# A change to a kernel

A Trainium2 kernel in Tile. Each change is traced through the code before it is run; then its result is given, and at the end why.

## The inputs

From the reference program:

~~~python
D_MODEL = 1024
BATCH = 1
SEQ = 512
DEPTH = 2
N_EVEN = (DEPTH + 1) // 2
N_ODD = DEPTH // 2
POOL_DIM = D_MODEL // 2
POOL_WINDOWS = (2, 4, 8, 16)
N_POOL_GROUPS = len(POOL_WINDOWS)
POOL_GROUP_DIM = POOL_DIM // N_POOL_GROUPS
MLA_HEADS = 8
QK_NOPE_DIM = 64
QK_ROPE_DIM = 32
QK_DIM = QK_NOPE_DIM + QK_ROPE_DIM
V_HEAD_DIM = 64
Q_LORA_RANK = 256
KV_LORA_RANK = 128
ROPE_BASE = 10000.0
Q_BLOCK = 128
EVEN_IN_DIM = POOL_DIM + Q_LORA_RANK + KV_LORA_RANK + QK_ROPE_DIM
EVEN_MIX_DIM = POOL_DIM + MLA_HEADS * V_HEAD_DIM
LRU_WIDTH = D_MODEL
LRU_HEADS = 4
LRU_HEAD_DIM = LRU_WIDTH // LRU_HEADS
CONV_WIDTH = 4
LRU_C = 8.0
MEM_TOKENS = 256
MEM_HEADS = 4
MEM_HEAD_DIM = D_MODEL // MEM_HEADS
D_FF = -(-8 * D_MODEL // (3 * 256)) * 256
RMS_EPS = 1e-6
NEG_INF = -1e30
kernel_name = "hybrid_pool_mla_rglru_memxattn"
~~~

The reference program's inputs, by name, type and shape:

~~~text
x: float32 [1, 512, 1024]
mem: float32 [1, 256, 1024]
positions: int32 [1, 512]
ev_norm: float32 [1, 1024]
ev_w_in: float32 [1, 1024, 928]
ev_pool_w: float32 [1, 4, 128, 128]
ev_pool_scale: float32 [1, 512]
ev_q_norm: float32 [1, 256]
ev_w_q_up: float32 [1, 256, 768]
ev_kv_norm: float32 [1, 128]
ev_w_kv_up: float32 [1, 128, 1024]
ev_w_out: float32 [1, 1024, 1024]
od_norm: float32 [1, 1024]
od_w_in: float32 [1, 1024, 2048]
od_conv_w: float32 [1, 4, 1024]
od_conv_b: float32 [1, 1024]
od_w_rgate: float32 [1, 4, 256, 256]
od_b_rgate: float32 [1, 1024]
od_w_igate: float32 [1, 4, 256, 256]
od_b_igate: float32 [1, 1024]
od_lambda: float32 [1, 1024]
od_w_out: float32 [1, 1024, 1024]
xa_norm_x: float32 [2, 1024]
xa_norm_mem: float32 [2, 1024]
xa_w_q: float32 [2, 1024, 1024]
xa_w_kv: float32 [2, 1024, 2048]
xa_w_o: float32 [2, 1024, 1024]
ffn_norm: float32 [2, 1024]
ffn_w_gate_up: float32 [2, 1024, 5632]
ffn_w_down: float32 [2, 2816, 1024]
final_norm: float32 [1024]
~~~

## The kernel

This version passes the check below.

~~~python
import math
from contextlib import ExitStack
import concourse.bass as bass
import concourse.tile as tile
from concourse import mybir
from concourse.masks import make_causal_mask, make_identity
from concourse._compat import with_exitstack
F32 = mybir.dt.float32
F32R = mybir.dt.float32r
BF16 = mybir.dt.bfloat16
I32 = mybir.dt.int32
AF = mybir.ActivationFunctionType
ALU = mybir.AluOpType
AX = mybir.AxisListType
PSUM = bass.MemoryType.PSUM
P = 128
T = 512
D = 1024
KD = D // P
NT = T // P
MEM = 256
NMT = MEM // P
HEADS = 8
QKD = 96
NOPE = 64
ROPE = 32
VD = 64
XHEADS = 4
XHD = 256
DFF = 2816
NF = DFF // P
FFN_PARTS = (8, 8, 6)
WARM = 12
EPS = 1e-6
PADW = 16
WINDOWS = (2, 4, 8, 16)
BANKS = {"mm": 2, "att": 2, "s": 2, "tr": 2}
VEC = {}
_off = 0
for _n, _w in (
    ("ev_norm", 8), ("ev_pool_scale", 4), ("ev_q_norm", 2), ("ev_kv_norm", 1),
    ("od_norm", 8), ("od_conv_w", 32), ("od_conv_b", 8), ("od_b_rgate", 8),
    ("od_b_igate", 8), ("od_lambda", 8), ("xa_norm_x", 16), ("xa_norm_mem", 16),
    ("ffn_norm", 16), ("final_norm", 8),
):
    VEC[_n] = _off
    _off += _w
NVEC = _off
CONST_INVF = 0
CONST_HALFPI = 1
CONST_CNT = 2
NCONST = CONST_CNT + len(WINDOWS) * PADW
TWO_PI_1 = 6.28125
TWO_PI_2 = 0.0019350051879882812
TWO_PI_3 = 3.019813448190689e-07
TWO_PI_4 = 1.0253376606378076e-11
class Weights:
    def __init__(self, kern, ap, name, parts=None, low=None):
        self.kern, self.ap, self.name = kern, ap, name
        self.low = low or kern.nc.vector
        self.pools = parts or (kern.wraw, kern.whi, kern.wlo)
        self.n, _, self.F = ap.shape
        self.group = max(1, 1024 // self.F)
        self.raw = {}
        self.parts = {}
    def get(self, i):
        if i in self.parts:
            return self.parts[i]
        k, nc, F = self.kern, self.kern.nc, self.F
        g = i // self.group
        if g not in self.raw:
            lo = g * self.group
            cnt = min(self.group, self.n - lo)
            raw = self.pools[0].tile([P, self.group, F], F32, name=f"{self.name}_raw{g}", tag="wraw")
            nc.sync.dma_start(raw[:, :cnt, :], self.ap[lo:lo + cnt].rearrange("n p f -> p n f"))
            self.raw[g] = raw
        src = self.raw[g][:, i % self.group, :]
        hi = self.pools[1].tile([P, F], F32R, name=f"{self.name}_h{i}", tag="whi")
        lo = self.pools[2].tile([P, F], F32R, name=f"{self.name}_l{i}", tag="wlo")
        nc.scalar.copy(hi, src)
        self.low.tensor_sub(lo, src, hi[:, :].bitcast(F32))
        self.parts[i] = (hi, lo)
        return hi, lo
class Trunk:
    def __init__(self, ctx, tc, ins, out):
        self.ctx, self.tc, self.nc, self.ins, self.out = ctx, tc, tc.nc, ins, out
        pool = lambda name, bufs=1, **kw: ctx.enter_context(tc.tile_pool(name=name, bufs=bufs, **kw))
        self.cst = pool("cst")
        self.xp = pool("xp")
        self.kfp = pool("kfp")
        self.wraw = pool("wraw", 2)
        self.whi = pool("whi", 3)
        self.wlo = pool("wlo", 3)
        self.inp = pool("inp", 4)
        self.actp = pool("act", 16)
        self.tp = pool("tmp", 2)
        self.rp = pool("rp", 1)
        self.sm = pool("sm", 12)
        self.psum = pool("psum", 2, space=PSUM)
        self.uid = 0
        self.flip = 0
    def nm(self, s):
        self.uid += 1
        return f"{s}_{self.uid}"
    def pair(self, side, n=T):
        return tuple(self.actp.tile([P, n], F32R, name=self.nm(f"act{side}"), tag=f"act{side}") for _ in range(2))
    def tmp(self, tag="t0", n=T, dt=F32):
        return self.tp.tile([P, n], dt, name=self.nm(tag), tag=tag)
    def small(self, n=4, tag="sm", bufs=12):
        return self.sm.tile([P, n], F32, name=self.nm(tag), tag=tag, bufs=bufs)
    def bank(self, tag="mm"):
        if tag == "any":
            self.flip ^= 1
            tag = ("mm", "att")[self.flip]
        return self.psum.tile([P, T], F32, name=self.nm(tag), tag=tag, bufs=BANKS[tag])
    def vec(self, name, c=0, n=1):
        o = VEC[name] + c
        return self.vecs[:, o:o + n]
    def split(self, src, hi, lo, scale=None):
        nc = self.nc
        if scale is None:
            nc.scalar.copy(hi, src)
            nc.vector.tensor_sub(lo, src, hi.bitcast(F32))
        else:
            nc.scalar.activation(hi, src, AF.Copy, scale=scale)
            nc.vector.scalar_tensor_tensor(lo, src, scale, hi.bitcast(F32), op0=ALU.mult, op1=ALU.subtract)
    def mm3(self, out, terms):
        nc = self.nc
        last = len(terms) - 1
        for i, (wh, wl, xh, xl) in enumerate(terms):
            nc.tensor.matmul(out, wh, xh, start=i == 0, stop=False)
            nc.tensor.matmul(out, wh, xl, start=False, stop=False)
            nc.tensor.matmul(out, wl, xh, start=False, stop=i == last)
    def rstd_cols(self, *sums, inner=None, bank="tr"):
        nc = self.nc
        ps = self.bank(bank)
        n = sum(s[2] for s in sums)
        v, y, w, r = (self.small(8) for _ in range(4))
        o = 0
        for ssq, dim, nt, _ in sums:
            terms = ssq if isinstance(ssq, tuple) else (ssq,)
            for t in range(nt):
                for i, a in enumerate(terms):
                    nc.tensor.matmul(ps[:, o + t:o + t + 1], a[:, t * P:(t + 1) * P], self.ones[:, 0:1],
                                     start=i == 0, stop=i == len(terms) - 1)
            o += nt
        o = 0
        if inner is not None:
            sq = self.small(8)
            nc.vector.tensor_mul(sq[:, :inner.shape[-1]], inner, inner)
        for _, dim, nt, _ in sums:
            if inner is None:
                nc.vector.tensor_scalar(v[:, o:o + nt], ps[:, o:o + nt], 1.0 / dim, EPS, op0=ALU.mult, op1=ALU.add)
            else:
                nc.vector.scalar_tensor_tensor(v[:, o:o + nt], ps[:, o:o + nt], 1.0 / dim, sq[:, :nt],
                                               op0=ALU.mult, op1=ALU.mult)
            o += nt
        if inner is not None:
            nc.vector.tensor_scalar(v[:, :n], v[:, :n], EPS, None, op0=ALU.add)
        nc.gpsimd.tensor_tensor(y[:, :n], v[:, :n], self.mhalf[:, :n], op=ALU.pow)
        nc.vector.tensor_mul(w[:, :n], y[:, :n], y[:, :n])
        nc.vector.tensor_mul(w[:, :n], w[:, :n], v[:, :n])
        nc.vector.tensor_scalar(w[:, :n], w[:, :n], -0.5, 1.5, op0=ALU.mult, op1=ALU.add)
        nc.vector.tensor_mul(r[:, :n], y[:, :n], w[:, :n])
        res, o = [], 0
        for _, _, nt, scale in sums:
            if inner is not None:
                nc.vector.scalar_tensor_tensor(r[:, o:o + nt], r[:, o:o + nt], scale or 1.0, inner,
                                               op0=ALU.mult, op1=ALU.mult)
            elif scale is not None:
                nc.vector.tensor_scalar(r[:, o:o + nt], r[:, o:o + nt], scale, None, op0=ALU.mult)
            res.append(r[:, o:o + nt])
            o += nt
        return res
    def bcast(self, cols, nt=NT, bank="tr"):
        nc = self.nc
        diag = self.tmp("t2", nt * P)
        for t in range(nt):
            nc.vector.tensor_scalar(diag[:, t * P:(t + 1) * P], self.ident, cols[:, t:t + 1], None, op0=ALU.mult)
        ps = self.bank(bank)
        nc.tensor.matmul(ps[:, :nt * P], self.ones, diag[:, :nt * P], start=True, stop=True)
        return ps
    def norm_row(self, ssq, dim):
        ps = self.bcast(self.rstd_cols((ssq, dim, NT, None))[0])
        R = self.rp.tile([P, T], F32, name=self.nm("R"), tag="R")
        self.nc.scalar.copy(R, ps)
        return R
    def add_square(self, ssq, src, first):
        nc = self.nc
        n = src.shape[-1]
        if first:
            nc.scalar.activation(ssq[:, :n], src, AF.Square)
        else:
            sq = self.tmp("t2", n)
            nc.scalar.activation(sq[:, :n], src, AF.Square)
            nc.gpsimd.tensor_add(ssq[:, :n], ssq[:, :n], sq[:, :n])
    def new_ssq(self):
        return self.rp.tile([P, T], F32, name=self.nm("ssq"), tag="ssq")
    def next_norm(self, side, gain, off):
        return {"side": side, "gain": gain, "off": off, "ssq": self.new_ssq(), "xg": []}
    def feed(self, nxt, m, x=None):
        x = self.x[m] if x is None else x
        if nxt["gain"] is not None:
            h, l = self.pair(nxt["side"])
            self.split(x, h, l, scale=self.vec(nxt["gain"], nxt["off"] + m))
            nxt["xg"].append((h, l))
        self.add_square(nxt["ssq"], x, m == 0)
    def linear(self, W, blk, xs, off=0, bank="mm"):
        h, l = W.get(blk)
        ps = self.bank(bank)
        self.mm3(ps, [(h[:, off + k * P:off + (k + 1) * P], l[:, off + k * P:off + (k + 1) * P], xh, xl)
                      for k, (xh, xl) in enumerate(xs)])
        return ps
    def residual(self, m, ps, nxt=None, src=None):
        self.nc.vector.tensor_add(self.x[m], ps, self.x[m] if src is None else src)
        if nxt is not None:
            self.feed(nxt, m)
    def out_proj(self, W, ys, nxt, base=0, bank="mm", first=False):
        for m in range(KD):
            src = self.load_x(m) if first else None
            self.residual(m, self.linear(W, base + m, ys, bank=bank), nxt, src)
    def setup(self):
        nc, ins = self.nc, self.ins
        c = self.cst
        self.vecs = c.tile([P, NVEC], F32, name="vecs", tag="vecs")
        nc.scalar.dma_start(self.vecs, ins["vecs"])
        self.ones = c.tile([P, P], F32, name="ones", tag="ones")
        nc.gpsimd.memset(self.ones, 1.0)
        warm = self.bank("tr")
        for _ in range(WARM):
            nc.tensor.matmul(warm[:, :P], self.ones, self.ones, start=True, stop=True)
        self.Rmem = None
        nxt = self.next_norm(0, "ev_norm", 0)
        self.Win = Weights(self, ins["ev_w_in"], "evin")
        for m in range(KD):
            xt = self.actp.tile([P, T], F32, name=self.nm("xin"), tag="act1")
            nc.sync.dma_start(xt, ins["xT"][m * P:(m + 1) * P, :])
            self.feed(nxt, m, xt)
            if m in (0, 2, 4, 6):
                self.Win.get(m // 2)
        self.ident = c.tile([P, P], F32, name="ident", tag="ident")
        make_identity(nc, self.ident)
        self.mhalf = c.tile([P, 8], F32, name="mhalf", tag="mhalf")
        nc.gpsimd.memset(self.mhalf, -0.5)
        self.identb = c.tile([P, P], BF16, name="identb", tag="identb")
        make_identity(nc, self.identb)
        self.maskb = c.tile([P, P], BF16, name="maskb", tag="maskb")
        make_causal_mask(nc, self.maskb, mask_val=-1e30)
        self.kc = c.tile([P, NCONST], F32, name="kc", tag="kc")
        nc.scalar.dma_start(self.kc, ins["consts"])
        return nxt
    def load_x(self, m):
        xt = self.inp.tile([P, T + PADW], F32, name=self.nm("xin"), tag="in")[:, :T]
        self.nc.sync.dma_start(xt, self.ins["xT"][m * P:(m + 1) * P, :])
        return xt
    def mem_load(self, keys):
        if keys:
            self.keys = self.kfp.tile([P, KD, MEM], F32, name=self.nm("keys"), tag="keys")
            tiles = [self.keys[:, m:m + 2, :] for m in range(0, KD, 2)]
        else:
            tiles = [self.inp.tile([P, 2, MEM], F32, name=self.nm("mem"), tag="in") for _ in range(KD // 2)]
        for i, t in enumerate(tiles):
            self.nc.sync.dma_start(t, self.ins["memT"][i * 2 * P:(i + 1) * 2 * P, :].rearrange("(m p) t -> p m t", p=P))
        return [t[:, i, :] for t in tiles for i in range(2)]
    def mem_gained(self, layer, pool, tag, keys=True):
        nc = self.nc
        mem = self.mem_load(keys)
        mg = pool.tile([P, 2, KD, MEM], F32R, name=self.nm("mg"), tag=tag)
        if self.Rmem is None:
            ssq = self.new_ssq()
            for m in range(KD):
                self.add_square(ssq, mem[m], m == 0)
            ps = self.bcast(self.rstd_cols((ssq, D, NMT, None), bank="mm")[0], NMT, bank="mm")
            self.Rmem = self.cst.tile([P, MEM], F32, name="Rmem", tag="Rmem")
            nc.scalar.copy(self.Rmem, ps[:, :MEM])
        res = []
        for m in range(KD):
            nc.gpsimd.tensor_mul(mem[m], mem[m], self.Rmem)
            self.split(mem[m], mg[:, 0, m, :], mg[:, 1, m, :], scale=self.vec("xa_norm_mem", layer * KD + m))
            res.append((mg[:, 0, m, :], mg[:, 1, m, :]))
        return res
    def mem_keys(self, layer, mg, m0, m1, low=None):
        if m0 == 0:
            self.Wk = Weights(self, self.ins["xa_w_k"], f"xk{layer}", low=low)
        Wk = self.Wk
        for m in range(m0, m1):
            wh, wl = Wk.get(layer * KD + m)
            ps = self.bank("mm")
            self.mm3(ps[:, :MEM], [(wh[:, k * P:(k + 1) * P], wl[:, k * P:(k + 1) * P], *mg[k]) for k in range(KD)])
            self.nc.scalar.copy(self.keys[:, m, :], ps[:, :MEM])
    def rope_table(self, pool, C):
        nc, v = self.nc, self.nc.vector
        CH = P // (ROPE // 2)
        W = T // CH
        nc.gpsimd.memset(C[:NOPE, :], 1.0)
        def tl(name, dt=F32):
            return pool.tile([P, W], dt, name=name, tag=name)
        pi, r, q, qh, ql, tail = tl("rp_i", I32), tl("rp_r"), tl("rp_q"), tl("rp_h", F32R), tl("rp_l"), tl("rp_t")
        nc.scalar.dma_start(pi, self.ins["pos_chunks"])
        v.tensor_copy(r, pi)
        v.tensor_scalar(r, r, self.kc[:, CONST_INVF:CONST_INVF + 1], None, op0=ALU.mult)
        def sub(dst, mult, piece):
            v.scalar_tensor_tensor(dst, mult, -piece, dst, op0=ALU.mult, op1=ALU.add)
        inv = 1.0 / (2.0 * math.pi)
        big = 1.5 * 2.0 ** 33
        v.tensor_scalar(q, r, inv, big, op0=ALU.mult, op1=ALU.add)
        v.tensor_scalar(q, q, big, None, op0=ALU.subtract)
        v.tensor_copy(qh, q)
        qhf = qh[:, :].bitcast(F32)
        v.tensor_sub(ql, q, qhf)
        sub(r, qhf, TWO_PI_1)
        sub(r, ql, TWO_PI_1)
        sub(r, qhf, TWO_PI_2)
        sub(r, ql, TWO_PI_2)
        v.tensor_scalar(tail, qhf, -TWO_PI_3, None, op0=ALU.mult)
        sub(tail, ql, TWO_PI_3)
        sub(tail, q, TWO_PI_4)
        big = 1.5 * 2.0 ** 23
        v.tensor_scalar(q, r, inv, big, op0=ALU.mult, op1=ALU.add)
        v.tensor_scalar(q, q, big, None, op0=ALU.subtract)
        sub(r, q, TWO_PI_1)
        sub(r, q, TWO_PI_2)
        sub(tail, q, TWO_PI_3)
        sub(tail, q, TWO_PI_4)
        v.tensor_add(r, r, tail)
        lim = 3.1415925
        v.tensor_scalar(r, r, lim, -lim, op0=ALU.min, op1=ALU.max)
        cos, sin, neg = tl("rp_c"), tl("rp_s"), tl("rp_n")
        nc.scalar.activation(q, r, AF.Abs)
        nc.scalar.activation(cos, q, AF.Sin, scale=-1.0, bias=self.kc[:, CONST_HALFPI:CONST_HALFPI + 1])
        nc.scalar.activation(sin, r, AF.Sin)
        nc.scalar.activation(neg, r, AF.Sin, scale=-1.0)
        for i, src in enumerate((cos, cos, neg, sin)):
            dst = C[NOPE + i * 16:NOPE + (i + 1) * 16, :]
            nc.scalar.dma_start(dst.rearrange("f (c t) -> f c t", c=CH), src[:, :])
    def even(self, nrm, nxt_spec):
        nc, ins, tc = self.nc, self.ins, self.tc
        xg, YS = nrm["xg"], nrm["side"]
        QS = 1 - YS
        Win = self.Win
        with ExitStack() as ctx:
            pool = ctx.enter_context(tc.tile_pool(name="ev", bufs=1))
            def ptile(name, n=T, dt=F32R):
                return pool.tile([P, n], dt, name=name, tag=name)
            C = ptile("ropeC", dt=F32)
            with tc.tile_pool(name="rope", bufs=1) as rope:
                self.rope_table(rope, C)
            pt = ctx.enter_context(tc.tile_pool(name="evpt", bufs=2))
            wsm = [ctx.enter_context(tc.tile_pool(name=f"evw{i}", bufs=1)) for i in "rhl"]
            z = [self.linear(Win, m, xg, bank="any") for m in range(4)]
            rx, = self.rstd_cols((nrm["ssq"], D, NT, None))
            R = self.rp.tile([P, T], F32, name=self.nm("R"), tag="R")
            nc.scalar.copy(R, self.bcast(rx))
            sq = [self.tmp(t) for t in ("t0", "t0", "t1")]
            cq = []
            for m in range(2):
                nc.scalar.activation(sq[m], z[m], AF.Square)
                h, l = ptile(f"cqh{m}"), ptile(f"cql{m}")
                self.split(z[m], h, l, scale=self.vec("ev_q_norm", m))
                cq.append((h, l))
            nc.scalar.activation(sq[2], z[2], AF.Square)
            rq, rk = self.rstd_cols(((sq[0], sq[1]), 256, NT, QKD ** -0.5), (sq[2], P, NT, None), inner=rx)
            Rk = self.tmp("t1")
            nc.scalar.copy(Rk, self.bcast(rk))
            ck = self.tmp("t0")
            nc.vector.scalar_tensor_tensor(ck, z[2], self.vec("ev_kv_norm"), Rk, op0=ALU.mult, op1=ALU.mult)
            ckh, ckl = ptile("ckh"), ptile("ckl")
            self.split(ck, ckh, ckl)
            cs, sw, rr = slice(NOPE, NOPE + ROPE), slice(NOPE + ROPE, P), slice(NOPE, P)
            kr = self.tmp("t0")
            nc.vector.tensor_mul(kr[rr], z[3][rr], R[rr])
            ta, tb = self.tmp("t1"), self.tmp("t1")
            nc.vector.tensor_mul(ta[rr], kr[rr], C[rr])
            nc.vector.tensor_mul(tb[cs], kr[sw], C[sw])
            nc.vector.tensor_mul(tb[sw], kr[cs], C[cs])
            nc.vector.tensor_add(ta[rr], ta[rr], tb[rr])
            qst = [[self.pair(QS) for _ in range(2)] for _ in range(2)]
            kst = [[self.pair(QS) for _ in range(2)] for _ in range(2)]
            krh, krl = kst[0][0]
            self.split(ta[rr], krh[rr], krl[rr])
            for kh, kl in (kst[0][1], *kst[1]):
                nc.scalar.copy(kh[rr], krh[rr].bitcast(F32))
                nc.vector.tensor_copy(kl[rr], krl[rr])
            CQ = C
            nc.vector.tensor_mul(CQ, self.bcast(rq), C)
            def u_tile(g):
                ps = self.linear(Win, 4 + g, xg)
                u = self.inp.tile([P, T + PADW], F32, name=self.nm("pu"), tag="in")
                nc.gpsimd.memset(u[:, :PADW], 0.0)
                nc.vector.tensor_mul(u[:, PADW:], ps, R)
                return u
            def pool_tile(g, u):
                s, start = u, 0
                for e in range(g + 1):
                    w = 1 << e
                    d = self.tmp("t1", T + PADW)
                    a = start + w
                    nc.gpsimd.tensor_add(d[:, a:], s[:, a:], s[:, a - w:T + PADW - w])
                    s, start = d, a
                hd = self.small(PADW, "hd", 2)
                o = CONST_CNT + g * PADW
                nc.vector.tensor_mul(hd, s[:, PADW:2 * PADW], self.kc[:, o:o + PADW])
                pooled = s[:, PADW:]
                nc.vector.scalar_tensor_tensor(pooled, pooled, 1.0 / WINDOWS[g], u[:, PADW:],
                                               op0=ALU.mult, op1=ALU.subtract)
                nc.vector.tensor_sub(pooled[:, :PADW], hd, u[:, PADW:2 * PADW])
                ph, pl = (pt.tile([P, T], F32R, name=self.nm("pp"), tag=f"pp{i}", bufs=1) for i in "hl")
                self.split(pooled, ph, pl)
                ps = self.bank("mm")
                o = slice(g * P, (g + 1) * P)
                self.mm3(ps, [(wph[:, o], wpl[:, o], ph, pl)])
                y = self.pair(YS)
                self.split(ps, *y, scale=self.vec("ev_pool_scale", g))
                y_pool.append(y)
            Wqkv = Weights(self, ins["ev_qkv"], "evqkv", wsm)
            KO, VO = 4 * P, 5 * P
            def q_head(h, wh, wl):
                o = (h % 2) * 2 * P
                ps = self.bank("att")
                self.mm3(ps, [(wh[:, o + k * P:o + (k + 1) * P], wl[:, o + k * P:o + (k + 1) * P], *cq[k])
                              for k in range(2)])
                t = self.tmp("t0")
                nc.vector.tensor_mul(t, ps, CQ)
                qh, ql = qst[h // 2 % 2][h % 2]
                nc.scalar.copy(qh, t)
                nc.gpsimd.tensor_sub(ql, t, qh[:, :].bitcast(F32))
                return qh, ql
            def k_pair(p, wh, wl):
                ps = self.bank("att")
                self.mm3(ps, [(wh[:, KO:KO + P], wl[:, KO:KO + P], ckh, ckl)])
                for i, (kh, kl) in enumerate(kst[p % 2]):
                    self.split(ps[i * NOPE:(i + 1) * NOPE], kh[:NOPE], kl[:NOPE])
                return kst[p % 2]
            def v_pair(wh, wl):
                ps = self.bank("att")
                for t in range(NT):
                    ts = slice(t * P, (t + 1) * P)
                    self.mm3(ps[:, ts], [(ckh[:, ts], ckl[:, ts], wh[:, VO:VO + P], wl[:, VO:VO + P])])
                h = pt.tile([P, T], F32R, name=self.nm("vh"), tag="vh", bufs=1)
                l = pt.tile([P, T], F32R, name=self.nm("vl"), tag="vl", bufs=1)
                self.split(ps, h, l)
                return h, l
            def attend(h, q, k, v, yh, yl):
                qh, ql = q
                kh, kl = k
                pr = [pt.tile([P, (i + 1) * P], F32, name=self.nm("pr"), tag=f"pr{i}", bufs=1 if i == 2 else 2) for i in range(NT)]
                for grp in ((0, 1), (2,), (3,)):
                    s = self.bank("s")
                    reg = {}
                    o = 0
                    for i in grp:
                        n = (i + 1) * P
                        qs = slice(i * P, n)
                        r = s[:, o:o + n]
                        nc.tensor.matmul(r, qh[:, qs], kh[:, :n], start=True, stop=False)
                        nc.tensor.matmul(r, qh[:, qs], kl[:, :n], start=False, stop=False)
                        nc.tensor.matmul(r, ql[:, qs], kh[:, :n], start=False, stop=False)
                        nc.tensor.matmul(s[:, o + n - P:o + n], self.identb, self.maskb, start=False, stop=True)
                        reg[i] = r
                        o += n
                    for i in grp:
                        self.softmax_row(reg[i], pr[i])
                tiles = {}
                for grp in ((0,), (1,), (2, 3)):
                    tr = self.bank("tr")
                    pos, o = {}, 0
                    for j in grp:
                        pos[j] = o
                        for i in range(j, NT):
                            nc.tensor.transpose(tr[:, o:o + P], pr[i][:, j * P:(j + 1) * P], self.ident)
                            o += P
                    b = 2 if grp == (0,) else 1
                    th = pt.tile([P, o], F32R, name=self.nm("pth"), tag=f"pth{grp[0]}", bufs=b)
                    tl = pt.tile([P, o], F32R, name=self.nm("ptl"), tag=f"ptl{grp[0]}", bufs=b)
                    self.split(tr[:, :o], th, tl)
                    for j in grp:
                        sl = slice(pos[j], pos[j] + T - j * P)
                        tiles[j] = th[:, sl], tl[:, sl]
                ps = self.bank("att")
                vh, vl = v
                for j in range(NT):
                    vs = slice(j * P, (j + 1) * P)
                    o = ps[:, j * P:]
                    th, tl = tiles[j]
                    nc.tensor.matmul(o, vh[:, vs], th, start=j == 0, stop=False)
                    nc.tensor.matmul(o, vh[:, vs], tl, start=False, stop=False)
                    nc.tensor.matmul(o, vl[:, vs], th, start=False, stop=j == NT - 1)
                rs = slice((h % 2) * VD, (h % 2 + 1) * VD)
                self.split(ps[rs], yh[rs], yl[rs])
            y_att = []
            def qkv_pair(p):
                wh, wl = Wqkv.get(p)
                q = [q_head(2 * p + i, wh, wl) for i in range(2)]
                return q, k_pair(p, wh, wl), (wh, wl)
            def att_pair(p, q, k, v):
                y = self.pair(YS)
                for i in range(2):
                    attend(2 * p + i, q[i], k[i], v, *y)
                y_att.append(y)
            us = [u_tile(g) for g in range(4)]
            y_pool = []
            wph, wpl = Weights(self, ins["ev_pool"], "evp").get(0)
            qkv = qkv_pair(0)
            for p in range(HEADS // 2):
                q, k, w = qkv
                v = v_pair(*w)
                qkv = qkv_pair(p + 1) if p + 1 < HEADS // 2 else None
                att_pair(p, q, k, v)
                if p == 0:
                    mg = self.mem_gained(0, self.xp, "x")
                else:
                    self.mem_keys(0, mg, 2 * p - 2, 2 * p, nc.gpsimd)
                pool_tile(p, us[p])
            self.mem_keys(0, mg, 6, KD)
            nxt = self.next_norm(QS, *nxt_spec)
            xall = self.xp.tile([P, KD, T], F32, name="x", tag="x")
            self.x = [xall[:, m, :] for m in range(KD)]
            self.out_proj(Weights(self, ins["ev_w_out"], "evout"), y_pool + y_att, nxt, first=True)
        return nxt
    def softmax_row(self, s, pr):
        nc = self.nc
        mx, sm, rc = self.small(1, "sx"), self.small(1, "sx"), self.small(1, "sx")
        nc.vector.reduce_max(mx, s, axis=AX.X, negate=True)
        nc.scalar.activation(pr, s, AF.Exp, bias=mx, scale=1.0, accum_out=sm)
        nc.vector.reciprocal(rc, sm)
        nc.gpsimd.tensor_scalar(pr, pr, rc, 0.0, op0=ALU.mult, op1=ALU.add)
    def cross(self, layer, nrm, nxt_spec, mg=None):
        nc, ins, tc = self.nc, self.ins, self.tc
        xg, OS = nrm["xg"], nrm["side"]
        QS = 1 - OS
        with ExitStack() as ctx:
            kvp = ctx.enter_context(tc.tile_pool(name=f"xkv{layer}", bufs=1))
            if mg is None:
                mg = self.mem_gained(layer, kvp, "mg", keys=False)
            Wv = Weights(self, ins["xa_w_v"], f"xv{layer}")
            Wq = Weights(self, ins["xa_w_q"], f"xq{layer}")
            Wo = Weights(self, ins["xa_w_o"], f"xo{layer}")
            def k_tile(m):
                h = kvp.tile([P, MEM], F32R, name=self.nm("kh"), tag=f"kh{m}")
                l = kvp.tile([P, MEM], F32R, name=self.nm("kl"), tag=f"kl{m}")
                self.split(self.keys[:, m, :], h, l)
                return h, l
            def v_half(half):
                banks = [self.bank("mm"), self.bank("att")]
                for kp in range(KD // 2):
                    wh, wl = Wv.get((layer * 2 + half) * (KD // 2) + kp)
                    for k2 in range(2):
                        k = 2 * kp + k2
                        ws = slice(k2 * T, (k2 + 1) * T)
                        for t in range(NMT):
                            ts = slice(t * P, (t + 1) * P)
                            a, b = mg[k]
                            nc.tensor.matmul(banks[t], a[:, ts], wh[:, ws], start=k == 0, stop=False)
                            nc.tensor.matmul(banks[t], a[:, ts], wl[:, ws], start=False, stop=False)
                            nc.tensor.matmul(banks[t], b[:, ts], wh[:, ws], start=False, stop=k == KD - 1)
                res = []
                for t in range(NMT):
                    h = kvp.tile([P, T], F32R, name=self.nm("vh"), tag=f"vh{half}{t}")
                    l = kvp.tile([P, T], F32R, name=self.nm("vl"), tag=f"vl{half}{t}")
                    self.split(banks[t], h, l)
                    res.append((h, l))
                return res
            def q_tile(m):
                ps = self.linear(Wq, layer * KD + m, xg)
                h, l = self.pair(QS)
                self.split(ps, h, l)
                return h, l
            def scores(hd):
                prs = []
                for half in range(NT // 2):
                    s = self.bank("s")
                    pr = kvp.tile([P, T], F32, name=self.nm("xpr"), tag="xpr", bufs=4)
                    for i in range(2):
                        t = 2 * half + i
                        ts = slice(t * P, (t + 1) * P)
                        self.mm3(s[:, i * MEM:(i + 1) * MEM],
                                 [(qs[2 * hd + d][0][:, ts], qs[2 * hd + d][1][:, ts], *kt[2 * hd + d])
                                  for d in range(2)])
                    mx, sm, rc = self.small(2, "sx"), self.small(2, "sx"), self.small(2, "sx")
                    s3 = s.rearrange("p (a b) -> p a b", a=2)
                    nc.vector.reduce_max(mx, s3, axis=AX.X, negate=True)
                    nc.vector.tensor_mul(mx, mx, sc[:, 2 * half:2 * half + 2])
                    for i in range(2):
                        t = 2 * half + i
                        sl = slice(i * MEM, (i + 1) * MEM)
                        nc.scalar.activation(pr[:, sl], s[:, sl], AF.Exp, scale=sc[:, t:t + 1],
                                             bias=mx[:, i:i + 1], accum_out=sm[:, i:i + 1])
                    nc.vector.reciprocal(rc, sm)
                    for i in range(2):
                        sl = slice(i * MEM, (i + 1) * MEM)
                        nc.gpsimd.tensor_scalar(pr[:, sl], pr[:, sl], rc[:, i:i + 1], 0.0, op0=ALU.mult, op1=ALU.add)
                    prs.append(pr)
                return prs
            def transposed(prs):
                res = []
                for j in range(NMT):
                    tr = self.bank("tr")
                    for t in range(NT):
                        o = (t % 2) * MEM + j * P
                        nc.tensor.transpose(tr[:, t * P:(t + 1) * P], prs[t // 2][:, o:o + P], self.ident)
                    h, l = self.pair(QS)
                    self.split(tr, h, l)
                    res.append((h, l))
                return res
            def values(hd, pT):
                for d in range(2):
                    half, c0 = divmod(hd * XHD + d * P, T)
                    ps = self.bank("att")
                    self.mm3(ps, [(vv[half][j][0][:, c0:c0 + P], vv[half][j][1][:, c0:c0 + P], *pT[j])
                                  for j in range(NMT)])
                    h, l = self.pair(OS)
                    self.split(ps, h, l)
                    o.append((h, l))
            sc = self.rstd_cols((nrm["ssq"], D, NT, XHD ** -0.5))[0]
            qs, kt, vv, o, prs = [], [], [], [], []
            for hd in range(XHEADS):
                for m in (2 * hd, 2 * hd + 1):
                    qs.append(q_tile(m))
                    kt.append(k_tile(m))
                prs.append(scores(hd))
            for hd in range(XHEADS):
                if hd % 2 == 0:
                    vv.append(v_half(hd // 2))
                values(hd, transposed(prs[hd]))
            nxt = self.next_norm(QS, *nxt_spec)
            self.out_proj(Wo, o, nxt, base=layer * KD)
        return nxt
    def ffn(self, layer, nrm, nxt_spec):
        nc, ins = self.nc, self.ins
        xg, side = nrm["xg"], nrm["side"]
        if nxt_spec is None:
            tail = lambda name, bufs: self.ctx.enter_context(self.tc.tile_pool(name=name, bufs=bufs))
            self.tail_pools = [tail("tailh", KD), tail("taill", KD)]
            self.outp = tail("out", 1)
        Wg = Weights(self, ins["ffn_gu"], f"gu{layer}")
        R = None
        nxt = None
        f0 = 0
        for pi, nf in enumerate(FFN_PARTS):
            last = nxt_spec is None and pi == len(FFN_PARTS) - 1
            parts = [self.wraw] + self.tail_pools if last else None
            Wd = Weights(self, ins[f"ffn_down{pi}"], f"dn{layer}_{pi}", parts)
            hs = []
            for f in range(f0, f0 + nf):
                pg = self.linear(Wg, (layer * NF + f) * 2, xg, bank="mm")
                pu = self.linear(Wg, (layer * NF + f) * 2 + 1, xg, bank="att")
                if R is None:
                    R = self.norm_row(nrm["ssq"], D)
                t = self.tmp("t0")
                nc.vector.tensor_mul(t, pg, R)
                nc.scalar.activation(t, t, AF.Silu)
                u = self.tmp("t1")
                nc.vector.tensor_mul(u, pu, R)
                nc.gpsimd.tensor_mul(u, u, t)
                h, l = self.pair(1 - side)
                self.split(u, h, l)
                hs.append((h, l))
            f0 += nf
            if last:
                self.tail(Wd, hs, layer * KD)
                break
            if f0 == NF:
                nxt = self.next_norm(side, *nxt_spec)
            self.out_proj(Wd, hs, nxt, base=layer * KD, bank="any")
        return nxt
    def odd(self, nrm, nxt_spec):
        nc, ins, tc = self.nc, self.ins, self.tc
        xg, side = nrm["xg"], nrm["side"]
        other = 1 - side
        Win = Weights(self, ins["od_w_in"], "odin")
        Wg = Weights(self, ins["od_gates"], "odg")
        Wo = Weights(self, ins["od_w_out"], "odout")
        with ExitStack() as ctx:
            pool = ctx.enter_context(tc.tile_pool(name="od", bufs=1))
            lru = ctx.enter_context(tc.tile_pool(name="odl", bufs=2))
            rst = pool.tile([P, T], F32, name="rst", tag="rst")
            pi = pool.tile([P, T], I32, name="opos", tag="opos")
            nc.scalar.dma_start(pi, ins["positions"].to_broadcast([P, T]))
            nc.vector.tensor_copy(rst, pi)
            nc.vector.tensor_scalar(rst, rst, 0.0, 1e4, op0=ALU.is_equal, op1=ALU.mult)
            sp = lambda s: pool.tile([P, KD], F32, name=s, tag=s)
            lam = self.vec("od_lambda", 0, KD)
            u, z, z2, ser, c8 = sp("sp_u"), sp("sp_z"), sp("sp_z2"), sp("sp_s"), sp("sp_c")
            nc.scalar.activation(u, lam, AF.Abs)
            nc.scalar.activation(u, u, AF.Exp, scale=-1.0)
            nc.vector.tensor_scalar(z, u, 2.0, None, op0=ALU.add)
            nc.vector.reciprocal(z, z)
            nc.vector.tensor_mul(z, z, u)
            nc.vector.tensor_mul(z2, z, z)
            nc.vector.tensor_scalar(ser, z2, 1.0 / 17, 1.0 / 15, op0=ALU.mult, op1=ALU.add)
            for d in (13, 11, 9, 7, 5, 3, 1):
                nc.vector.tensor_mul(ser, ser, z2)
                nc.vector.tensor_scalar(ser, ser, 1.0 / d, None, op0=ALU.add)
            nc.vector.tensor_mul(ser, ser, z)
            nc.vector.tensor_scalar(c8, lam, -1.0, 0.0, op0=ALU.mult, op1=ALU.max)
            nc.vector.scalar_tensor_tensor(c8, ser, 2.0, c8, op0=ALU.mult, op1=ALU.add)
            nc.vector.tensor_scalar(c8, c8, 8.0, None, op0=ALU.mult)
            xc = []
            def conv_tile(m):
                ps = self.linear(Win, KD + m, xg)
                xb = lru.tile([P, T + 3], F32, name=self.nm("xb"), tag="xb")
                nc.gpsimd.memset(xb[:, :3], 0.0)
                nc.vector.tensor_mul(xb[:, 3:], ps, self.Rrow)
                t = self.tmp("t0")
                w = lambda j: self.vec("od_conv_w", j * KD + m)
                nc.vector.tensor_scalar(t, xb[:, 0:T], w(0), self.vec("od_conv_b", m), op0=ALU.mult, op1=ALU.add)
                for j in range(1, 4):
                    nc.vector.scalar_tensor_tensor(t, xb[:, j:j + T], w(j), t, op0=ALU.mult, op1=ALU.add)
                h, l = self.pair(other)
                self.split(t, h, l)
                xc.append((h, l))
            lt = lambda s: lru.tile([P, T], F32, name=self.nm(s), tag=s)
            hs = []
            def lru_head(hd):
                xs = xc[2 * hd:2 * hd + 2]
                ms = (2 * hd, 2 * hd + 1)
                rs, is_, as_, ts = [], [], [], []
                for d, m in enumerate(ms):
                    for lst, name, off, bias in ((rs, "r", d, "od_b_rgate"), (is_, "i", 2 + d, "od_b_igate")):
                        ps = self.linear(Wg, hd, xs, off=off * 2 * P, bank="att")
                        t = lt(name)
                        nc.scalar.activation(t, ps, AF.Sigmoid, bias=self.vec(bias, m))
                        lst.append(t)
                for d, m in enumerate(ms):
                    nc.vector.scalar_tensor_tensor(rs[d], rs[d], c8[:, m:m + 1], rst, op0=ALU.mult, op1=ALU.add)
                    a, th = lt("a"), lt("th")
                    nc.scalar.activation(a, rs[d], AF.Exp, scale=-1.0)
                    nc.scalar.activation(th, rs[d], AF.Tanh)
                    nc.scalar.activation(rs[d], a, AF.Square)
                    nc.vector.scalar_tensor_tensor(th, rs[d], 1.0, th, op0=ALU.add, op1=ALU.mult)
                    as_.append(a)
                    ts.append(th)
                for d, m in enumerate(ms):
                    xh, xl = xs[d]
                    nc.scalar.activation(ts[d], ts[d], AF.Sqrt)
                    nc.vector.tensor_add(rs[d], xh.bitcast(F32), xl.bitcast(F32))
                    nc.gpsimd.tensor_mul(is_[d], is_[d], rs[d])
                    nc.vector.tensor_mul(ts[d], ts[d], is_[d])
                    h = pool.tile([P, T], F32, name=f"h{m}", tag=f"h{m}")
                    nc.vector.tensor_tensor_scan(h, as_[d], ts[d], 0.0, op0=ALU.mult, op1=ALU.add)
                    hs.append(h)
            ys = []
            def gate_tile(m):
                ps = self.linear(Win, m, xg)
                t = self.tmp("t1")
                nc.vector.tensor_mul(t, ps, self.Rrow)
                nc.scalar.activation(t, t, AF.Gelu_apprx_tanh)
                nc.vector.tensor_mul(t, t, hs[m])
                h, l = self.pair(other)
                self.split(t, h, l)
                ys.append((h, l))
            self.Rrow = self.norm_row(nrm["ssq"], D)
            for hd in range(4):
                conv_tile(2 * hd)
                conv_tile(2 * hd + 1)
                lru_head(hd)
                if hd == 1:
                    mg = self.mem_gained(1, pool, "mg")
            self.mem_keys(1, mg, 0, KD)
            for m in range(KD):
                gate_tile(m)
            nxt = self.next_norm(side, *nxt_spec)
            self.out_proj(Wo, ys, nxt)
        return nxt
    def tail(self, W, ys, base):
        nc = self.nc
        H = T // 2
        nt = NT // 2
        for half in range(2):
            hs = slice(half * H, (half + 1) * H)
            ssq = self.tmp("t0")[:, :H]
            for m in range(KD):
                wh, wl = W.get(base + m)
                ps = self.bank(("mm", "att", "s")[m % 3])[:, :H]
                self.mm3(ps, [(wh[:, k * P:(k + 1) * P], wl[:, k * P:(k + 1) * P], yh[:, hs], yl[:, hs])
                              for k, (yh, yl) in enumerate(ys)])
                x = self.x[m][:, hs]
                nc.vector.tensor_add(x, ps, x)
                if m == 0:
                    nc.scalar.activation(ssq, x, AF.Square)
                    continue
                sq = self.tmp("t2")[:, :H]
                nc.scalar.activation(sq, x, AF.Square)
                if m < KD - 1:
                    nc.gpsimd.tensor_add(ssq, ssq, sq)
                if half == 1:
                    self.finish(m - 1, 0, H, R)
            if half == 1:
                self.finish(KD - 1, 0, H, R)
            R = self.bcast(self.rstd_cols(((ssq, sq), D, nt, None))[0], nt)
        for m in range(KD):
            self.finish(m, 1, H, R)
    def finish(self, m, half, H, R):
        nc = self.nc
        hs = slice(half * H, (half + 1) * H)
        t = self.outp.tile([P, H], F32, name=self.nm("o"), tag=f"o{m}")
        nc.vector.scalar_tensor_tensor(t, self.x[m][:, hs], self.vec("final_norm", m), R[:, :H],
                                       op0=ALU.mult, op1=ALU.mult)
        nc.sync.dma_start(self.out[m * P:(m + 1) * P, hs], t)
@with_exitstack
def tile_trunk(ctx: ExitStack, tc: tile.TileContext, ins, out, stop=99):
    k = Trunk(ctx, tc, ins, out)
    nrm = k.setup()
    stages = [
        lambda n: k.even(n, ("xa_norm_x", 0)),
        lambda n: k.cross(0, n, ("ffn_norm", 0)),
        lambda n: k.ffn(0, n, ("od_norm", 0)),
        lambda n: k.odd(n, ("xa_norm_x", KD)),
        lambda n: k.cross(1, n, ("ffn_norm", KD)),
        lambda n: k.ffn(1, n, None),
    ]
    for s in stages[:stop]:
        nrm = s(nrm)
    if stop < len(stages):
        for m in range(KD):
            k.nc.sync.dma_start(out[m * P:(m + 1) * P, :], k.x[m])
def layout(inputs):
    import numpy as np
    a = {n: np.asarray(v) for n, v in inputs.items()}
    con = np.ascontiguousarray
    def mt(w):
        k, m = w.shape
        return w.reshape(k // P, P, m // P, P).transpose(2, 1, 0, 3).reshape(m // P, P, k)
    def cols(v):
        return v.reshape(-1, P).T
    d = {}
    d["xT"] = con(a["x"][0].T)
    d["memT"] = con(a["mem"][0].T)
    d["positions"] = con(a["positions"])
    d["pos_chunks"] = con(np.tile(a["positions"].reshape(8, T // 8), (16, 1)))
    z = a["ev_w_in"][0]
    kr = z[:, 896:928]
    ks = np.concatenate([kr[:, 16:], kr[:, :16]], axis=1)
    d["ev_w_in"] = con(mt(np.concatenate([z[:, 512:896], kr, ks, kr, ks, z[:, :512]], axis=1)))
    q = a["ev_w_q_up"][0].reshape(2, P, HEADS, QKD)
    q = np.concatenate([q, q[..., 80:96], q[..., 64:80]], axis=-1)
    q = q.transpose(2, 1, 0, 3).reshape(4, 2, P, 2 * P).transpose(0, 2, 1, 3).reshape(4, P, 4 * P)
    kv = a["ev_w_kv_up"][0].reshape(P, 4, 2, 2, NOPE).transpose(1, 0, 3, 2, 4).reshape(4, P, 2 * P)
    d["ev_qkv"] = con(np.concatenate([q, kv], axis=2))
    d["ev_pool"] = con(a["ev_pool_w"][0].transpose(1, 0, 2).reshape(1, P, 512))
    d["ev_w_out"] = con(mt(a["ev_w_out"][0]))
    d["od_w_in"] = con(mt(a["od_w_in"][0]))
    g = np.stack([a["od_w_rgate"][0], a["od_w_igate"][0]], axis=1)
    d["od_gates"] = con(g.reshape(4, 2, 2, P, 2, P).transpose(0, 3, 1, 4, 2, 5).reshape(4, P, 1024))
    d["od_w_out"] = con(mt(a["od_w_out"][0]))
    L = a["xa_w_q"].shape[0]
    d["xa_w_q"] = con(np.concatenate([mt(a["xa_w_q"][i]) for i in range(L)]))
    d["xa_w_k"] = con(np.concatenate([mt(a["xa_w_kv"][i][:, :D]) for i in range(L)]))
    v = a["xa_w_kv"][:, :, D:].reshape(L, 4, 2, P, 2, T)
    d["xa_w_v"] = con(v.transpose(0, 4, 1, 3, 2, 5).reshape(L * 8, P, 2 * T))
    d["xa_w_o"] = con(np.concatenate([mt(a["xa_w_o"][i]) for i in range(L)]))
    gu = a["ffn_w_gate_up"].reshape(L, KD, P, 2, NF, P)
    d["ffn_gu"] = con(gu.transpose(0, 4, 3, 2, 1, 5).reshape(L * NF * 2, P, D))
    f0 = 0
    for i, nf in enumerate(FFN_PARTS):
        d[f"ffn_down{i}"] = con(np.concatenate([mt(a["ffn_w_down"][l][f0 * P:(f0 + nf) * P]) for l in range(L)]))
        f0 += nf
    parts = {n: cols(a[n]) for n in VEC}
    d["vecs"] = con(np.concatenate([parts[n] for n in VEC], axis=1))
    c = np.zeros((P, NCONST), np.float32)
    invf = np.float32(10000.0) ** (-np.arange(0, ROPE, 2, dtype=np.float32) / np.float32(ROPE))
    c[:, CONST_INVF] = invf[np.arange(P) // 8]
    c[:, CONST_HALFPI] = math.pi / 2
    for i, w in enumerate(WINDOWS):
        c[:, CONST_CNT + i * PADW:CONST_CNT + (i + 1) * PADW] = 1.0 / np.minimum(np.arange(PADW) + 1, w)
    d["consts"] = c
    return d
def kernel(**inputs):
    import numpy as np
    import concourse.bacc as bacc
    from concourse.bass_utils import run_bass_kernel_spmd
    arrays = layout(inputs)
    nc = bacc.Bacc("TRN2", target_bir_lowering=False, num_devices=1)
    ins = {n: nc.dram_tensor(f"in_{n}_dram", v.shape, mybir.dt.from_np(v.dtype), kind="ExternalInput").ap()
           for n, v in arrays.items()}
    out = nc.dram_tensor("out_0_dram", (D, T), F32, kind="ExternalOutput").ap()
    with tile.TileContext(nc, schedule_with_timeline_sim=True) as tc:
        tile_trunk(tc, ins, out)
    r = run_bass_kernel_spmd(nc, [{f"in_{n}_dram": v for n, v in arrays.items()}], core_ids=[0])
    return np.ascontiguousarray(np.asarray(r.results[0]["out_0_dram"]).T)[None]
~~~

## The check

Each version is built for the chip and then run in the instruction-level simulator with its race detector on. The run must end, and the outputs must be finite and agree with the reference within bounds. A version can fail by a data race, a semaphore race, a deadlock, NaN or inf, wrong values, a read of memory that it has not written, or a refusal by the build. The simulator fills memory that was never written with NaN and refuses most reads of bytes that still belong to an earlier tile. Tile gives a tile its slot at its first write; tiles of one tag take their slots in the order in which the code first writes them, while other ready work may be reordered; a deadlock over slots is found when the kernel is built.

## Change 1, to the kernel above

~~~diff
--- before.py
+++ after.py
@@ -1,5 +1,5 @@
 import math
-from contextlib import ExitStack
+from contextlib import ExitStack, contextmanager
 import concourse.bass as bass
 import concourse.tile as tile
 from concourse import mybir
@@ -709,56 +709,72 @@
                 h, l = self.pair(other)
                 self.split(t, h, l)
                 xc.append((h, l))
-            lt = lambda s: lru.tile([P, T], F32, name=self.nm(s), tag=s)
             hs = []
-            def lru_head(hd):
-                xs = xc[2 * hd:2 * hd + 2]
-                ms = (2 * hd, 2 * hd + 1)
-                rs, is_, as_, ts = [], [], [], []
-                for d, m in enumerate(ms):
-                    for lst, name, off, bias in ((rs, "r", d, "od_b_rgate"), (is_, "i", 2 + d, "od_b_igate")):
-                        ps = self.linear(Wg, hd, xs, off=off * 2 * P, bank="att")
-                        t = lt(name)
-                        nc.scalar.activation(t, ps, AF.Sigmoid, bias=self.vec(bias, m))
-                        lst.append(t)
-                for d, m in enumerate(ms):
-                    nc.vector.scalar_tensor_tensor(rs[d], rs[d], c8[:, m:m + 1], rst, op0=ALU.mult, op1=ALU.add)
-                    a, th = lt("a"), lt("th")
-                    nc.scalar.activation(a, rs[d], AF.Exp, scale=-1.0)
-                    nc.scalar.activation(th, rs[d], AF.Tanh)
-                    nc.scalar.activation(rs[d], a, AF.Square)
-                    nc.vector.scalar_tensor_tensor(th, rs[d], 1.0, th, op0=ALU.add, op1=ALU.mult)
-                    as_.append(a)
-                    ts.append(th)
-                for d, m in enumerate(ms):
-                    xh, xl = xs[d]
-                    nc.scalar.activation(ts[d], ts[d], AF.Sqrt)
-                    nc.vector.tensor_add(rs[d], xh.bitcast(F32), xl.bitcast(F32))
-                    nc.gpsimd.tensor_mul(is_[d], is_[d], rs[d])
-                    nc.vector.tensor_mul(ts[d], ts[d], is_[d])
-                    h = pool.tile([P, T], F32, name=f"h{m}", tag=f"h{m}")
-                    nc.vector.tensor_tensor_scan(h, as_[d], ts[d], 0.0, op0=ALU.mult, op1=ALU.add)
-                    hs.append(h)
+            table = []
+            def act(out, src, fn, **kw):
+                table.append(nc.scalar.activation(out, src, fn, **kw).ins)
+            @contextmanager
+            def run():
+                if not table:
+                    yield
+                    return
+                with tc.issue_after(table[-1]):
+                    yield
+            def lru_heads(heads):
+                ms = [2 * hd + d for hd in heads for d in range(2)]
+                rs, is_, ts = {}, {}, {}
+                with run():
+                    for m in ms:
+                        hd, d = divmod(m, 2)
+                        xs = xc[2 * hd:2 * hd + 2]
+                        for lst, name, off, bias in ((rs, "r", d, "od_b_rgate"), (is_, "i", 2 + d, "od_b_igate")):
+                            ps = self.linear(Wg, hd, xs, off=off * 2 * P, bank="att")
+                            lst[m] = lru.tile([P, T], F32, name=self.nm(name), tag=name, bufs=4)
+                            act(lst[m], ps, AF.Sigmoid, bias=self.vec(bias, m))
+                    for m in ms:
+                        xh, xl = xc[m]
+                        x = self.tmp("t1")
+                        nc.gpsimd.tensor_add(x, xh[:, :].bitcast(F32), xl[:, :].bitcast(F32))
+                        nc.gpsimd.tensor_mul(is_[m], is_[m], x)
+                        nc.vector.scalar_tensor_tensor(rs[m], rs[m], c8[:, m:m + 1], rst, op0=ALU.mult, op1=ALU.add)
+                with run():
+                    for m in ms:
+                        ts[m] = pool.tile([P, T], F32, name=f"h{m}", tag=f"h{m}")
+                        a2 = self.tmp("t0")
+                        act(ts[m], rs[m], AF.Tanh)
+                        act(a2, rs[m], AF.Exp, scale=-2.0)
+                        act(rs[m], rs[m], AF.Exp, scale=-1.0)
+                        nc.vector.scalar_tensor_tensor(ts[m], a2, 1.0, ts[m], op0=ALU.add, op1=ALU.mult)
+                with run():
+                    for m in ms:
+                        act(ts[m], ts[m], AF.Sqrt)
+                        nc.vector.tensor_mul(is_[m], ts[m], is_[m])
+                        nc.vector.tensor_tensor_scan(ts[m], rs[m], is_[m], 0.0, op0=ALU.mult, op1=ALU.add)
+                        hs.append(ts[m])
             ys = []
             def gate_tile(m):
                 ps = self.linear(Win, m, xg)
-                t = self.tmp("t1")
+                t = self.actp.tile([P, T], F32, name=self.nm("g"), tag=f"act{other}")
                 nc.vector.tensor_mul(t, ps, self.Rrow)
-                nc.scalar.activation(t, t, AF.Gelu_apprx_tanh)
+                return t
+            self.Rrow = self.norm_row(nrm["ssq"], D)
+            for m in range(4):
+                conv_tile(m)
+            lru_heads((0, 1))
+            for m in range(4, KD):
+                conv_tile(m)
+            lru_heads((2, 3))
+            mg = self.mem_gained(1, pool, "mg")
+            self.mem_keys(1, mg, 0, KD)
+            gates = [gate_tile(m) for m in range(KD)]
+            with run():
+                for m, t in enumerate(gates):
+                    act(t, t, AF.Gelu_apprx_tanh)
+            for m, t in enumerate(gates):
                 nc.vector.tensor_mul(t, t, hs[m])
                 h, l = self.pair(other)
                 self.split(t, h, l)
                 ys.append((h, l))
-            self.Rrow = self.norm_row(nrm["ssq"], D)
-            for hd in range(4):
-                conv_tile(2 * hd)
-                conv_tile(2 * hd + 1)
-                lru_head(hd)
-                if hd == 1:
-                    mg = self.mem_gained(1, pool, "mg")
-            self.mem_keys(1, mg, 0, KD)
-            for m in range(KD):
-                gate_tile(m)
             nxt = self.next_norm(side, *nxt_spec)
             self.out_proj(Wo, ys, nxt)
         return nxt
~~~

### Trace

1. Hunks in order.
 - The import gains `contextmanager`.
 - `lt`, with tags "a" and "th" and two buffers per tag, goes. Tags "r" and "i" become `bufs=4`.
 - `act` records each activation's `.ins` in `table`. `run` wraps blocks in `tc.issue_after(table[-1])`.
 - `lru_head(hd)` becomes `lru_heads(heads)`: two heads at a time, in three passes, Sigmoid, then Tanh/Exp, then Sqrt. The scan now writes into the "h{m}" tile. The temporaries are t1 (`x`) and t0 (`a2`).
 - `gate_tile` takes its F32 tile from `self.actp` under tag `act{other}` instead of `tmp("t1")`, and only multiplies by `Rrow`.
 - The driver runs conv 0..3, heads (0,1), conv 4..7, heads (2,3), then `mem_gained`, `mem_keys`, all eight gates, all Gelus, and finally the multiply and split loop.

2. Arithmetic of the recurrence. Before: `a = exp(-r)`, `rs = a^2`, `th = (a^2 + 1) * tanh(r)`, then sqrt, times `i*x`. After: `a2 = exp(-2r)`, `ts = (a2 + 1) * ts` with ts = tanh(r), `rs = exp(-r)` written in place, sqrt, times `i*x`. Is `rs` overwritten before its readers? The Tanh and the `scale=-2.0` Exp come earlier in code on the same in-order engine, and Tile tracks the dependency. The scan takes `rs[m]` as a and `is_[m]` as b and overwrites `ts[m]`, which is not one of its inputs. The values agree.

3. Indices. For heads (0,1), `ms` = 0,1,2,3. For m=3, `divmod` gives hd 1, d 1, `xs = xc[2:4]`, offsets 1 and 3 times 256, as before. For heads (2,3), `ms` = 4..7, and m=7 uses `xc[6:8]`, which exists after conv 4..7. `hs` is appended 0..3 and then 4..7, so `hs[m]` is right.

4. Slots in `lru`. Tags r and i: four tiles are live per call. The second call needs the slots of the first, which are free after the first call's scans, and these depend on nothing in the second call. Space: r, i, a, th at two buffers of 2 KiB was 16 KiB per partition; r and i at four is 16 KiB. No growth. Tags t0 and t1 have two slots each; every `x` dies at `nc.gpsimd.tensor_mul(is_[m], is_[m], x)` and every `a2` at the scalar_tensor_tensor, so rotation advances.

5. Operands. The GpSimd `tensor_add` reads the SBUF tiles `xh` and `xl` and writes an SBUF temporary; no PSUM operand reaches GpSimd, which the Trainium skill says it cannot access. The Sigmoid reads PSUM on ScalarE, which is allowed.

6. Ordering edges. Can `issue_after` close a cycle? Each block after the first refers to `table[-1]` on entry, the last activation already traced, and adds edges only from later ScalarE instructions to it. The edges point backwards in code order, so a cycle would need an earlier activation that waits for a later one. In the first pass of heads (2,3), the Sigmoids and the `Wg` copies wait for the Sqrt of m=3, which needs only heads (0,1). That closes.

7. Moved memory work. `mem_gained(1, pool, "mg")` now follows both head passes; `mem_keys` still follows it, and `self.keys` is set inside `mem_load` before `mem_keys` writes it. The first read of the keys is in `cross(1)`. Nothing is read ahead of its write.

8. Slots of `act{other}`. The pool is `self.actp = pool("act", 16)`, so each tag has 16 slots. Conv fills them: 8 pairs in `xc`, 16 tiles. Their last readers are the `Wg` matmuls and the GpSimd add in the two head passes, so all 16 become free without anything from the gates. The inputs `xg` sit under `act{side}`, the other tag, and take none.

9. Next are the gates: `gates = [gate_tile(m) for m in range(KD)]` first-writes 8 tiles of [P, T] F32 under `act{other}`. They take 8 slots, leaving 8. Each gate is held through the Gelu, `tensor_mul(t, t, hs[m])`, and both reads in `split`: `nc.scalar.copy(hi, src)` and `nc.vector.tensor_sub(lo, src, hi.bitcast(F32))`.

10. The question is whether 8 gates and 16 `ys` tiles fit through 16 slots. Before pair m, the gates 0..m-1 are done and 2m `ys` tiles are held, so free slots are 8 + m - 2m = 8 - m.
 - m=0: 8 free, h and l take 2, gate 0 is released, 7 free.
 - m=1: 7 free, 2 taken, 1 returned, 6 free.
 - m=4: 4 free, 2 taken, 1 returned, 3 free.
 - m=6: 2 free, 2 taken, gate 6 returned, 1 free.
 - m=7: 1 free. `h` takes it. Held now: 14 tiles of `ys` 0..6, h of pair 7, and gate 7, which is 16. `l` has no slot.

11. Can a slot come back for that `l`? Gate 7 is released only after all its accessors, and the last is the `tensor_sub` that writes `l` itself. The `ys` tiles 0..6 are read by `out_proj`, whose every block is one accumulation over all eight pairs, `for k, (xh, xl) in enumerate(xs)`; block 0 already needs `xl` of pair 7, and the tiles are needed until block 7. The h of pair 7 is read by the same sub and by `out_proj`. So all 16 holders wait, directly or through `out_proj`, on the write that wants the 17th slot.

12. Does reordering escape it? Tiles of one tag are first written in code order: gates, then pairs. The holding set at the last tile is the same on every schedule, because gate 7 and the 15 earlier `ys` tiles must all be live there. In the old code the gate temporary lived in t1, so exactly 16 tiles were needed.

13. Weighing: steps 2 to 7 close, and the slot cycle of steps 10 and 11 is certain on every schedule and is found while the kernel is being built. The forecast is a deadlock over the `act{other}` slots at the lo tile of the last gate pair.

Verdict before the run: it deadlocks (chance of passing: 3 in 100).

### Result

The version deadlocked.

~~~text
DeadlockException: Deadlock detected!
Tile mm_975_7277 (needed by I-7278, InstMatmult from kernel.py::131) is waiting for a slot of tag 'mm' of pool 'psum' (bufs=2); all of that tag's slots are held by mm_968_7201, mm_971_7238.
Tile odout_h3_7312 (needed by I-7314, InstTensorCopy from kernel.py::80) is waiting for a slot of tag 'whi' of pool 'whi' (bufs=3); all of that tag's slots are held by odout_h0_7197, odout_h1_7234, odout_h2_7273.
Tile odout_raw5_7388 (needed by I-7389, InstDMACopy from kernel.py::75) is waiting for a slot of tag 'wraw' of pool 'wraw' (bufs=2); all of that tag's slots are held by odout_raw3_7310, odout_raw4_7349.
Tile act1_966_7191 (needed by I-7193, InstTensorTensor from kernel.py::123) is waiting for a slot of tag 'act1' of pool 'act' (bufs=16); all of that tag's slots are held by act1_951_7155, act1_952_7156, act1_953_7160, act1_954_7161, act1_955_7165, act1_956_7166, act1_957_7170, act1_958_7171, act1_959_7175, act1_960_7176, act1_961_7180, act1_962_7181, act1_963_7185, act1_964_7186, act1_965_7190, g_950_7144.
If the tiles on a line above must be live at the same time, raise bufs= for their tag or give some of them another tag.
  line 893, in kernel: with tile.TileContext(nc, schedule_with_timeline_sim=True) as tc:
~~~

## Trying a fix

Steps 10 and 11 found it: act1_966_7191, the last lo tile, waits while act1_951 to act1_965 and g_950_7144 hold all 16 act1 slots. The gate must die before its split; hs[m], already allocated, can take the product without more space.

~~~diff
--- before.py
+++ after.py
@@ -772,7 +772,7 @@
                     act(t, t, AF.Gelu_apprx_tanh)
             for m, t in enumerate(gates):
-                nc.vector.tensor_mul(t, t, hs[m])
+                nc.vector.tensor_mul(hs[m], t, hs[m])
                 h, l = self.pair(other)
-                self.split(t, h, l)
+                self.split(hs[m], h, l)
                 ys.append((h, l))
             nxt = self.next_norm(side, *nxt_spec)
~~~

Each gate now ends at its multiply, which needs no act1 slot. Before pair m, 7 - m gates and 2m ys tiles remain, leaving 9 - m slots free; pair 7 finds exactly two. The in-place product overwrites hs[m] after its scan, and the split is its only later reader. No tile is added. The remaining risk is a second fault that the deadlock hid in the reordered activations or the output projection; the code shows none, so a pass is likely. Chance of passing: 90 in 100.

The patched version passed the check.

The run confirms that the build ends and the values agree; the patched version was not run on a chip. The patch cures the fault for the check: gate 7's slot now returns before the last `l` needs it. No part of the change is given up. One wording is too strong: "The gate must die before its split". Gates under another tag would also do, such as `lru`'s r and i, eight slots idle after the scans; no run tested that.

## Why change 1 failed

The rule comes from the slot counts in the code and the message: a tile keeps its slot until its last accessor has run, so a tag needs as many slots as tiles that must be live together. Here the last accessor of the gate was the instruction that needed the missing slot. In the original kernel the gate lived in `self.tmp("t1")`, so the `ys` pairs had the tag to themselves and filled it exactly.

On a chip. The build stops while the instructions are being ordered, so no program exists and nothing reaches a chip.

The trace in hindsight. Steps 9 to 11 decided it, and the message shows the waiting tile and the 16 holders that they name.

Two false steps. Step 1 says "The scan now writes into the "h{m}" tile". The old scan also wrote `h`, a tile of tag `h{m}`; what is new is that the Tanh and Sqrt intermediates live there. Step 6 calls `table[-1]` "the last activation already traced". It is the last one that `act` recorded: the `AF.Copy` activations in the splits of `mem_gained` are traced after the Sqrt of m=7, and the Gelu block still refers to that Sqrt. The edges point backwards in code order all the same.

The patched version keeps the `issue_after` blocks, the two-head passes and the moved memory work, so the doubts of steps 2 to 7 are settled for the check. The trace named no second fault, and the run showed none.

To carry over. When a temporary moves into a tag whose slots also hold long-lived outputs, count at each first write the tiles of that tag that must be live together, and check whether the last accessors of the holders wait, directly or through other instructions, on the write that needs a slot.
